# A change to a kernel

A Trainium2 kernel in Tile. Each change is traced through the code before it is run; then its result is given, and at the end why.

## The inputs

From the reference program:

~~~python
D_MODEL = 1024
BATCH = 1
SEQ = 256
DEPTH = 1
D_CONV = D_MODEL // 2
D_POOL = D_MODEL // 2
D_SC = D_MODEL // 2
CONV_A_K = 31
SC_K = 3
POOL_WINDOWS = (2, 4, 8, 16)
N_POOL_GROUPS = len(POOL_WINDOWS)
POOL_GROUP_DIM = D_POOL // N_POOL_GROUPS
POOL_OUT_DIM = D_MODEL // N_POOL_GROUPS
MAX_WINDOW = max(POOL_WINDOWS)
N_BRANCH = 3
PROJ_SPLITS = (D_CONV, 2 * D_CONV, 2 * D_CONV + D_POOL, 2 * D_CONV + D_POOL + D_SC,
               2 * D_CONV + D_POOL + 2 * D_SC, 2 * D_CONV + D_POOL + 3 * D_SC)
D_IN_PROJ = 2 * D_CONV + D_POOL + 3 * D_SC + N_BRANCH * D_MODEL
N_MEM = 256
XATTN_HEADS = 4
XATTN_HEAD_DIM = D_MODEL // XATTN_HEADS
MOE_GROUPS = 4
EXPERTS_PER_GROUP = 4
N_EXPERTS = MOE_GROUPS * EXPERTS_PER_GROUP
EXPERT_TOP_K = 2
D_EXPERT = D_MODEL // 4
EPS = 1e-6
GRID_W = 64
ATT_HEADS = 8
ATT_KV_HEADS = 2
ATT_HEAD_DIM = 64
ATT_Q_DIM = ATT_HEADS * ATT_HEAD_DIM
ATT_KV_DIM = ATT_KV_HEADS * ATT_HEAD_DIM
ATT_BLOCK = 128
ROPE_THETA = 10000.0
X_HEADS = 4
def setup_inputs(seed=0):
    out = dict(first_inputs(seed))
    for name, value in second_inputs(seed + 1).items():
        if name != "x":
            out[name + "_2"] = value
    return out
def setup_inputs(seed=0):
    import zlib
    import numpy as np
    out = dict(_drawn_inputs(seed))
    spreads = {}
    factors = {'pool_scale': 3.448,
     'norm_x_g': 8.0,
     'norm_mem_g': 3.503,
     'b_rg': 28.109,
     'b_re': 22.265,
     'q_norm_g_2': 8.0,
     'k_norm_g_2': 6.54,
     'conv_b_2': 3.912,
     'hg_lb_2': 2.778,
     'hg_out_norm_g_2': 3.006}
    for name, (base, spread) in spreads.items():
        noise = np.random.default_rng([zlib.crc32(name.encode()), seed]).standard_normal(out[name].shape)
        drawn = base * np.exp(spread * noise) if base else spread * noise
        out[name] = jnp.asarray(drawn.astype(out[name].dtype))
    for name, factor in factors.items():
        out[name] = (out[name] * factor).astype(out[name].dtype)
    return out
~~~

## The kernel

This version passes the check below. Parts that the changes do not touch are left out, as marked.

~~~python
import copy
from contextlib import ExitStack, contextmanager
import numpy as np
import concourse.bacc as bacc
import concourse.bass as bass
import concourse.tile as tile
from concourse import mybir
from concourse.bass_utils import run_bass_kernel_spmd
F32 = mybir.dt.float32
F32R = mybir.dt.float32r
U8 = mybir.dt.uint8
AF = mybir.ActivationFunctionType
# ... lines 13 to 15 left out
P = 128
T = 256
D = 1024
EPS = 1e-6
PE = ("pe", None)
# ... lines 21 to 32 left out
    def both(name, groups, turn, rows=np.arange(1024)):
# ... lines 34 to 94 left out
VOFF = {}
# ... lines 96 to 102 left out
        self.hi, self.lo, self.nk = hi, lo, nk
# ... lines 104 to 120 left out
        self.pe, self.on, self.done, self.busy = False, None, False, False
# ... lines 122 to 129 left out
class Clock:
    LAG = 0.13
    def __init__(self):
        self.free = {"pe": 0.0, "dve": 0.0, "act": 0.0, "dma": 1.7}
        self.log, self.last, self.func = {}, 0.0, None
    @staticmethod
    def span(ap):
        row = ap.ap[0][0]
        lo = ap.offset % row
        return ap.tensor.name, lo, lo + sum(s * (n - 1) for s, n in ap.ap[1:]) + 1
    def when(self, reads, writes=(), eng=None):
        t = 0.0
        for aps, every in ((reads, False), (writes, True)):
            for ap in aps:
                name, lo, hi = self.span(ap)
# ... lines 145 to 148 left out
    def issue(self, eng, cost, reads, writes, lag=0.0):
        end = max(self.free[eng], self.when(reads, writes, eng)) + cost
        self.free[eng] = end
        end += lag
        for ap in writes:
            name, lo, hi = self.span(ap)
# ... lines 155 to 157 left out
        for ap in reads:
            name, lo, hi = self.span(ap)
# ... lines 160 to 196 left out
class Net:
    BANKS, MORE = 4, 6
    HI, LO, STG = 4, 3, 6
# ... lines 200 to 206 left out
        self.V = Engine(self.c, tc.nc.vector, "dve")
        self.S = Engine(self.c, tc.nc.scalar, "act")
# ... lines 209 to 213 left out
        self.big = pool("big", 8)
# ... lines 215 to 221 left out
        self.live, self.held = [], {}
        self.pieces, off = [], 0
        for name, _, rows, cols in PLAN:
# ... lines 225 to 231 left out
    def name(self, s):
        self.uid += 1
        return f"{s}{self.uid}"
    def tile(self, pool, shape, dt, tag, bufs):
        t = pool.tile(shape, dt, tag=tag, name=self.name(tag), bufs=bufs)
        name, ring = t.tensor.name, self.rings.setdefault((id(pool), tag), [])
        if len(ring) >= bufs:
            busy = self.busy() if tag == "b" else {x.tensor.name for x in self.kept.get(tag, {}).values()}
            old = min([x for x in ring if x not in busy] or ring, key=self.c.used)
            self.c.born(name, self.c.used(old))
            ring.remove(old)
        ring.append(name)
        return t
# ... lines 245 to 259 left out
    def t8(self, dt=F32):
        return self.tile(self.big, [P, 8, T], dt, "t8", 8)
# ... lines 262 to 267 left out
    def row(self, tag, bufs=1, pool=None):
        return self.tile(pool or self.sml, [P, T], F32, tag, bufs)
    def vec(self, name, i, n=1):
        o, _ = VOFF[name]
# ... lines 272 to 278 left out
    def spawn(self, gen, prio):
        t = Task(gen, prio, self.now)
        self.tasks.append(t)
        self.tasks.sort(key=lambda x: x.prio)
        return t
# ... lines 284 to 295 left out
        at = t.at()
# ... lines 297 to 301 left out
    def wait(*ts):
        yield None, lambda: max(t.ready for t in ts) if all(t.done for t in ts) else None
# ... lines 304 to 323 left out
    def room(self, tag, bufs):
# ... lines 325 to 327 left out
    def split_weight(self, eng, n, src):
# ... lines 329 to 334 left out
        else:
            lo = self.tile(self.wsp, [P, 1024], F32R, "wlo", self.LO)[:, :w]
# ... lines 337 to 346 left out
    def cost(self, n):
        name, nk, nc, _ = self.pieces[n]
        return nk * nc / 1024 * (1.3 if name.startswith("w_e") else 2.7)
    def load(self, most=1 << 30):
        while self.n_dma < min(len(self.pieces), most):
            _, nk, nc, off = self.pieces[self.n_dma]
# ... lines 353 to 366 left out
        for _ in range(n):
# ... lines 368 to 375 left out
        at = c.when([], [out])
# ... lines 377 to 392 left out
    def need(self, t, until=None):
# ... lines 394 to 413 left out
    def drain(self, *ts):
        for t in ts:
            self.need(t)
    def bank(self, n=1):
        def free():
            if len(self.live) + n > self.banks:
                return None
            ring, busy = self.rings.get((id(self.ps), "b"), []), self.busy()
            idle = sorted(self.c.used(x) for x in ring if x not in busy)
            k = n - 1 - (8 - len(ring))
            return 0.0 if k < 0 else idle[k] if k < len(idle) else None
        yield "pe", free
        bs = [self.bank_tile() for _ in range(n)]
        return bs[0] if n == 1 else bs
    def acquire(self, tag, n, most):
        yield None, lambda: 0.0 if self.held.get(tag, 0) + n <= most else None
        self.held[tag] = self.held.get(tag, 0) + n
# ... lines 431 to 441 left out
    def unbank(self, *bs):
        for b in bs:
            self.live.remove(b.tensor.name)
    def gtile(self):
        self.banks = self.BANKS
        room = lambda: len(self.busy()) <= 6
# ... lines 448 to 454 left out
        for _ in range(n):
# ... lines 456 to 466 left out
    def take(self, name):
        nm, nk, ncol, _ = self.pieces[self.used]
# ... lines 469 to 472 left out
        hi, lo = self.whi.pop(self.used), self.wlo.pop(self.used)
# ... lines 474 to 479 left out
        at = self.c.when(aps, out)
        while at > self.now + 0.1 and self.advance():
            pass
    def mm(self, out, lhsT, rhs, start, stop):
        n = size(rhs)
        slow = rhs.dtype == F32
        self.c.issue("pe", max(0.107 if slow else 0.027, 0.0022 + n * (4 if slow else 1) / 2400.0), [lhsT, rhs], [out])
        self.nc.tensor.matmul(out, lhsT, rhs, start=start, stop=stop, skip_group_check=True)
    def transpose(self, out, in_, ident):
        self.c.issue("pe", 0.213, [in_], [out])
        self.nc.tensor.transpose(out, in_, ident)
# ... lines 491 to 493 left out
        for _ in range(npc):
# ... lines 495 to 524 left out
        for _ in range(npc):
# ... lines 526 to 544 left out
        return Act(*[self.tile(p, [P, 2, T], F32R, "ea", 6) for _ in range(2)], nk)
# ... lines 546 to 553 left out
    def split_gain(self, act, x, gain, k):
        self.S.activation(act.hi[:, k], x[:, k], AF.Copy, scale=gain)
        self.V.scalar_tensor_tensor(act.lo[:, k], x[:, k], gain, act.hi[:, k], op0=ALU.mult, op1=ALU.subtract)
# ... lines 557 to 563 left out
        self.S.activation(s, ms, AF.Abs_reciprocal_sqrt, bias=self.eps if eps is None else eps)
        return s
    def newton(self, out, ms, w, seed, eps=EPS):
        a = self.small(w)
        self.V.scalar_tensor_tensor(a, ms, eps, seed, op0=ALU.add, op1=ALU.mult)
        self.V.scalar_tensor_tensor(a, a, -0.5, seed, op0=ALU.mult, op1=ALU.mult)
        self.V.scalar_tensor_tensor(out, a, 1.5, seed, op0=ALU.add, op1=ALU.mult)
# ... lines 571 to 598 left out
    def rms(self, tiles, r, rc=None):
        b = yield from self.bank()
        for n, acc in enumerate(tiles):
# ... lines 602 to 613 left out
        self.unbank(b)
    def memory(self, mem, gname, act, r=None, rc=None):
        m, st = self.t8(), self.Sum(self, "macc")
        self.dma(self.nc.sync, m, mem)
        def parts():
# ... lines 619 to 624 left out
            if r is not None:
                for k in range(0, 8, 2):
                    st.add(m[:, k:k + 2])
                    yield
        t = self.spawn(parts(), 2)
        act.dep = [t] * 8
        return (self.rms_task(st, t, None, rc, 2), self.rms_task(st, t, r, None, 6)) if r is not None else t
    def k_proj(self, name, act, g, kT, rt, r):
        ps = self.lin(name, act)
        def ev():
            yield from self.wait(rt)
# ... lines 636 to 639 left out
    def v_proj(self, name, act, g, v, rt, rc):
        ps = self.lin_tok(name, act)
        def ev():
            yield from self.wait(rt)
# ... lines 644 to 647 left out
    def softmax(self, ps, scale, nscale):
        nb, sm, rs = [self.col(2, "smx", 16) for _ in range(3)]
        self.V.tensor_reduce(nb, ps, axis=AX.X, op=ALU.max)
        self.V.tensor_mul(nb, nb, nscale)
        p = self.t2("prob", 4, self.ph[0])
# ... lines 653 to 658 left out
        for i in range(2):
            self.V.tensor_scalar(p[:, i], p[:, i], rs[:, i:i + 1], None, op0=ALU.mult)
        return p
    def scales(self, rt, rc, by):
        sc = [self.col(2, "scl", 4) for _ in range(2)]
        def gen():
            yield from self.wait(rt)
            for t, b in zip(sc, (by, -by)):
                self.V.tensor_scalar(t, rc, b, None, op0=ALU.mult)
        return self.spawn(gen(), 0), sc
    def transpose_p(self, p):
        b = yield from self.bank()
        bt = b.rearrange("p (a t) -> p a t", a=2)
        for m in range(2):
            for i in range(2):
                self.transpose(bt[:, m, i * P:(i + 1) * P], p[:, i, m * P:(m + 1) * P], self.ident)
        pT = self.t2("probT", 2, self.ph[0])
        yield
        self.S.copy(pT, bt)
        self.unbank(b)
        return pT
    def xhead(self, h, q, kT, v, out, deps, vdep, sc):
        yield from self.wait(*deps)
        yield from self.acquire("prob", 1, 4)
        b = yield from self.bank()
# ... lines 684 to 688 left out
        p = yield from self.softmax(s, *sc)
        self.unbank(b)
# ... lines 691 to 694 left out
        b = yield from self.bank()
# ... lines 696 to 703 left out
        self.unbank(b)
    def xattn(self, name, act, rt, rc, kT, v, kdep, vdep, fill):
        out = self.new_act()
        self.warm(AF.Exp)
        sct, sc = self.scales(rt, rc, 1.0 / 16)
        def ev(q, ps):
            for s in self.PAIRS:
                self.S.copy(q[:, s], ps[:, s])
                yield
        for g in range(2):
# ... lines 714 to 716 left out
            for h in (2 * g, 2 * g + 1):
                t = self.spawn(self.xhead(h, q, kT, v, out, (qd, kdep[g], sct), vdep, sc), 1)
# ... lines 719 to 721 left out
    def consts(self):
# ... lines 723 to 743 left out
        self.ident = c[:, 0:128]
# ... lines 745 to 751 left out
    def warm_up(self):
        b = self.bank_tile()
        for _ in range(self.WARM):
            self.mm(b[:, :P], self.ones1024, self.ones1024, True, True)
        self.unbank(b)
# ... lines 757 to 760 left out
    def late_consts(self):
# ... lines 762 to 765 left out
        m32 = self.t8().rearrange("p a t -> p (a t)")[:, :7 * P].rearrange("p (l t) -> p l t", l=7)
        self.dma(nc.sync, m32, a["masks"])
        nc.gpsimd.tensor_copy(self.masks, m32)
    def router_gain(self):
        yield None, lambda: self.c.when([self.wr32])
        for k in range(8):
            self.V.tensor_scalar(self.wr[:, k], self.wr32[:, k], self.vec("norm_ffn_g", k), None, op0=ALU.mult)
# ... lines 773 to 777 left out
    def mixer(self, raw, rt, r, act, keys, values):
        V, S = self.V, self.S
# ... lines 780 to 782 left out
        def a_ev(g, ps):
            yield from self.wait(rt)
# ... lines 785 to 797 left out
        conv = self.spawn(self.conv_a(apad, a_done, aact), 5)
# ... lines 799 to 802 left out
        def c_ev(g, ps):
            s = self.t2("ev", 2)
            S.copy(s, ps[:, 0:2])
# ... lines 806 to 812 left out
        def conv_c():
            for b in range(4):
                yield from self.wait(*c_done[:b // 2 + 1])
# ... lines 816 to 818 left out
                for j in (1, 2):
                    V.scalar_tensor_tensor(cc[:, b], cpad[:, b, j:j + T], wj(j), cc[:, b],
                                           op0=ALU.mult, op1=ALU.add)
                yield
        cconv = self.spawn(conv_c(), 1)
        cact = self.new_act(4)
        ps = self.lin(w, act)
        def cb_ev(ps):
            yield from self.wait(cconv)
            for g, s in enumerate(self.PAIRS):
# ... lines 829 to 832 left out
        def gates(n=2):
# ... lines 834 to 838 left out
            for _ in range(n):
# ... lines 840 to 844 left out
        merged = [self.v4() for _ in range(2)]
        mdep = [None, None]
        def c_out(g, ps):
            yield from self.wait(g2[g][1])
# ... lines 849 to 854 left out
        bands = self.t8().rearrange("p a t -> p (a t)")[:, :1536].rearrange("p (b t) -> p b t", b=4)
        self.dma(self.nc.sync, bands, self.a["bands"])
        ps = self.lin_tok(w, act)
        u = self.ph[0].tile([P, 2, 512], F32, name="u")
        def u_ev(ps):
            for i in range(2):
                S.copy(u[:, i], ps[i])
# ... lines 862 to 864 left out
        def pool_task():
            yield from self.wait(ud)
            for g in range(2):
                b = yield from self.bank()
# ... lines 869 to 875 left out
                self.unbank(b)
                yield
        pt = self.spawn(pool_task(), 1)
        g1 = gates()
        self.need(pt)
        def p_out(g, ps, dep):
            yield from self.wait(g1[g][1], dep)
            for s in self.PAIRS:
                t = self.t2()
                for i in range(2):
                    m = s.start + i
                    V.scalar_tensor_tensor(t[:, i], ps[:, m], self.vec("pool_scale", 4 * g + m),
                                           g1[g][0][:, m], op0=ALU.mult, op1=ALU.mult)
# ... lines 889 to 891 left out
        for g in range(2):
            ps = self.gtile()
            (whi, wlo), = self.take("w_pool_grp")
            for m in range(4):
                ms, k = slice(m * P, (m + 1) * P), 2 * g + m // 2
                self.mm(ps[:, m], whi[:, ms], pact.hi[:, k], m % 2 == 0, False)
                self.mm(ps[:, m], whi[:, ms], pact.lo[:, k], False, False)
# ... lines 899 to 905 left out
        def a_out(g, ps):
            yield from self.wait(g0[g][1], mdep[g])
            ts = [self.t2("ev", 2) for _ in self.PAIRS]
# ... lines 909 to 911 left out
            for j, (t, s) in enumerate(zip(ts, self.PAIRS)):
# ... lines 913 to 915 left out
            for j, t in enumerate(ts):
# ... lines 917 to 920 left out
        self.drain(*[t for t in mact.dep[4:5]])
        return mact
    def conv_a(self, apad, done, aact):
        V, S = self.V, self.S
        acc = self.v4()
        for g in range(2):
            yield from self.wait(done[g])
# ... lines 928 to 932 left out
            for j in range(1, 31):
                for b in bs:
                    V.scalar_tensor_tensor(acc[:, b], apad[:, b, j:j + T], w(b, j), acc[:, b],
                                           op0=ALU.mult, op1=ALU.add)
# ... lines 937 to 939 left out
        b = yield from self.bank()
# ... lines 941 to 946 left out
        st = self.Sum(self, "macc")
        for s in self.PAIRS:
            st.add(acc[:, s])
        yield PE
        self.mean_bc(var, st.acc, self.ones512)
# ... lines 952 to 954 left out
        self.unbank(b)
        yield
        for i in range(4):
            V.scalar_tensor_tensor(acc[:, i], acc[:, i], self.vec("ln_a_g", i), rl, op0=ALU.mult, op1=ALU.mult)
            S.activation(acc[:, i], acc[:, i], AF.Silu, bias=self.vec("ln_a_b", i))
            yield
        for g, s in enumerate(self.PAIRS):
            self.split(aact, 2 * g, 2, acc[:, s])
            yield
    def residual(self, name, act, gname, turn=0):
        nxt = self.new_act() if gname else None
        st = self.Sum(self)
        ts = []
        def ev(g, ps):
# ... lines 969 to 976 left out
            for j in range(2):
                k = 4 * g + 2 * j
                st.add(self.x[:, k:k + 2])
                yield
        both = self.lin_both(name, act, turn) if turn else None
        for g in range(2):
            ps = next(both) if turn else self.lin(name, act)
            ts.append(self.evac(ev(g, ps), nxt, range(4 * g, 4 * g + 4)))
        return nxt, st, ts
    def rms_task(self, st, after, r, rc=None, prio=0):
        def gen():
            if after is not None:
                yield from self.wait(after)
                self.warm(AF.Abs_reciprocal_sqrt)
            yield from self.rms(st.tiles, r, rc)
        return self.spawn(gen(), prio)
    def pc(self, w):
        return self.col(2 * w, "rt", 24).rearrange("p (i e) -> p i e", i=2)
    def first_max(self, src):
        V = self.V
        b4 = lambda t: t.to_broadcast([P, 2, 4])
        mx, oh, im = self.pc(1), self.pc(4), self.pc(1)
        V.tensor_reduce(mx, src, axis=AX.X, op=ALU.max)
        V.tensor_tensor(oh, src, b4(mx), op=ALU.is_ge)
        V.tensor_mul(oh, oh, self.idx4[:, None, :].to_broadcast([P, 2, 4]))
        V.tensor_reduce(im, oh, axis=AX.X, op=ALU.max)
        V.tensor_tensor(oh, oh, b4(im), op=ALU.is_equal)
        return mx, oh
    def route(self, rc, sel):
        V, S = self.V, self.S
        bank = yield from self.bank()
        lg = bank[:, 0:40].rearrange("p (i e) -> p i e", i=2)
# ... lines 1009 to 1014 stand in the diff
        for i in range(2):
            V.scalar_tensor_tensor(l[:, i], lg[:, i], rc[:, i:i + 1], self.br, op0=ALU.mult, op1=ALU.add)
        mg, ohg = self.first_max(l[:, :, 0:4])
        yield PE
        rkp = bank[:, 64:72].rearrange("p (i g) -> p i g", i=2)
        cnt = bank[:, 72:76]
        self.mm(rkp[:, 0], self.tri, ohg[:, 0], False, True)
        self.mm(rkp[:, 1], self.ones, ohg[:, 0], False, False)
        self.mm(rkp[:, 1], self.tri, ohg[:, 1], False, True)
        for i in range(2):
            self.mm(cnt, self.ones, ohg[:, i], False, i == 1)
        eg, sg = self.pc(4), self.pc(1)
        V.tensor_sub(eg, l[:, :, 0:4], b4(mg))
        S.activation(eg, eg, AF.Exp)
        le = l[:, :, 4:20].rearrange("p i (g e) -> p i g e", g=4)
        pr = self.t1(32).rearrange("p (i g e) -> p i g e", i=2, g=4)
        for i in range(2):
            V.tensor_mul(pr[:, i], le[:, i], ohg[:, i, :, None].to_broadcast([P, 4, 4]))
        ls = self.pc(4)
        for i in range(2):
# ... lines 1035 to 1041 left out
        V.tensor_reduce(rk, rm, axis=AX.X, op=ALU.add)
        for g in range(4):
            for i in range(2):
                V.tensor_scalar(sel[:, i, g], self.iota, rk[:, i], ohg[:, i, g:g + 1],
                                op0=ALU.is_equal, op1=ALU.mult)
        self.routed = (ohg, rk)
        yield
        cm = self.pc(1)
        V.tensor_reduce(cm[:, 0], cnt, axis=AX.X, op=ALU.max)
        V.tensor_copy(self.most, cm[:, 0])
        self.unbank(bank)
        V.tensor_reduce(sg, eg, axis=AX.X, op=ALU.add)
        l2 = self.pc(4)
        V.scalar_tensor_tensor(l2, oh1, -3.0e38, ls, op0=ALU.mult, op1=ALU.add)
        _, oh2 = self.first_max(l2)
        V.tensor_add(oh1, oh1, oh2)
        V.tensor_mul(ex, ex, oh1)
        V.tensor_reduce(s2, ex, axis=AX.X, op=ALU.add)
        V.tensor_mul(s2, s2, sg)
        V.reciprocal(s2, s2)
        sv = self.col(16).rearrange("p (i e) -> p i e", i=2)
# ... lines 1063 to 1074 stand in the diff
        self.V.scalar_tensor_tensor(s, h[:, T:2 * T], sc[:, 1 + e:2 + e], s, op0=ALU.mult, op1=ALU.mult)
        yield PE
        for j in range(2):
            self.transpose(h[:, j * P:(j + 1) * P], s[:, j * P:(j + 1) * P], self.ident)
        yield
# ... lines 1080 to 1087 stand in the diff
            self.mm(h, xh[:, k], wlo, False, False)
            self.mm(h, xl[:, k], whi, False, k == nk - 1)
            k += 1
        return k
    def down_mm(self, y, ea, k, whi, wlo, first, last):
        for half in range(2):
            o, cs = y[half], slice(half * 512, (half + 1) * 512)
            self.mm(o, ea[0][:, k], whi[:, cs], first, False)
            self.mm(o, ea[0][:, k], wlo[:, cs], False, False)
            self.mm(o, ea[1][:, k], whi[:, cs], False, last)
    def overflow(self, xh, xl, loads):
        V, S = self.V, self.S
        p = self.ph[0]
        ohg, rk = self.routed
        past = p.tile([P, 2, 1], F32, name="past")
# ... lines 1103 to 1112 stand in the diff
            V.tensor_sub(lo, s, hi)
            return hi, lo
        for g in range(4):
            sel = p.tile([P, 2, P], F32R, tag="osel", name=self.name("osel"))
            selT = p.tile([P, T], F32R, tag="oselT", name=self.name("oselT"))
            for i in range(2):
                V.tensor_scalar(sel[:, i], self.iota, past[:, i], ohg[:, i, g:g + 1], op0=ALU.is_equal, op1=ALU.mult)
            b = bank()
# ... lines 1121 to 1129 stand in the diff
                self.gather_split(xg[:, 0, k], xg[:, 1, k], b, k)
            y = gt().flat
            for e in range(4):
                h, k = bank(), 0
                ups, downs = loads[4 * g + e]
                for n in ups:
# ... lines 1136 to 1148 stand in the diff
                V.tensor_sub(yt[:, 1, cs], y[half], yt[:, 0, cs])
            for half in range(2):
                o = gt()
                for m in range(4):
                    for c in range(2):
                        d = (4 * half + m) * P
                        self.mm(o[:, m], yt[:, c, d:d + P], selT, c == 0 and m % 2 == 0, c == 1)
                for s in self.PAIRS:
                    k = slice(4 * half + s.start, 4 * half + s.stop)
                    V.tensor_add(self.x[:, k], self.x[:, k], o[:, s])
    def gather(self, out, xh, xl, sel, k):
        for n, (xp, i) in enumerate([(xp, i) for i in range(2) for xp in (xh, xl)]):
            self.mm(out, xp[:, i, k * P:(k + 1) * P], sel[:, i], n == 0, n == 3)
    def gather_split(self, hi, lo, ps, k):
        g = self.vec("norm_ffn_g", k)
        self.S.activation(hi, ps, AF.Copy, scale=g)
        self.V.scalar_tensor_tensor(lo, ps, g, hi, op0=ALU.mult, op1=ALU.subtract)
    def moe(self, st, xdone, fill):
        V, S = self.V, self.S
        p = self.ph[0]
        rc = self.col(2, "rc", 2)
        rt = self.rms_task(st, xdone[1], None, rc)
        xh, xl = [self.t8(F32R).rearrange("p a t -> p (a t)").rearrange("p (i d) -> p i d", i=2) for _ in range(2)]
        sel = p.tile([P, 2, 4, P], F32R, name="sel")
        sc = p.tile([P, 4, 8], F32, name="sc")
        self.most = p.tile([P, 1], mybir.dt.int32, name="most")
        def xtok():
            for half in range(2):
                yield from self.wait(xdone[half])
                for i in range(2):
                    b = yield from self.bank()
                    for j in range(4):
                        self.transpose(b[:, j * P:(j + 1) * P], self.x[:, half * 4 + j, i * P:(i + 1) * P], self.ident)
                    yield
                    cs = slice(half * 512, half * 512 + 512)
                    S.copy(xh[:, i, cs], b)
                    V.tensor_sub(xl[:, i, cs], b, xh[:, i, cs])
                    self.unbank(b)
                    yield
        def routing():
# ... lines 1189 to 1197 stand in the diff
        loads = [(of("w_e_gu", e), of("w_e_down", e)) for e in range(16)]
        ET = mybir.EngineType
        most = self.nc.values_load(self.most[0:1, 0:1], engines=[ET.PE, ET.Activation, ET.DVE, ET.SP],
                                   min_val=0, max_val=T)
        clock = copy.deepcopy(self.c.__dict__)
        with self.phase("ovf"):
            with self.tc.If(most > P):
                self.overflow(xh, xl, loads)
# ... lines 1206 to 1243 stand in the diff
            gs = slice(g * P, (g + 1) * P)
            (h,), k = self.gbanks(1), 0
            for _ in range(4):
                for wb in self.take("w_e_gu"):
                    self.settle(wb + (xgh[:, k, gs], xgl[:, k, gs]), [h])
                    k = self.up_mm(h, xgh[:, :, gs], xgl[:, :, gs], [wb], k)
                    self.run()
            ea = self.new_ea()
            t = self.groups[-1][1] = self.spawn(self.expert_hidden(h, sc[:, g], e % 4, ea), 0)
            return ea, t
        def combine(g, y, after):
            yt = self.t8(F32R).rearrange("p a t -> p (a t)").rearrange("p (c d) -> p c d", c=2)
            for j in range(2):
                cs = slice(j * 512, j * 512 + 512)
                S.copy(yt[:, 0, cs], y[j])
                V.tensor_sub(yt[:, 1, cs], y[j], yt[:, 0, cs])
                yield
            for m in range(8):
                if m % 4 == 0:
                    yield "pe", lambda: 0.0 if after is None else after.ready if after.done else None
                for c in range(2):
                    self.mm(dn[m // 2][:, m % 2], yt[:, c, m * P:(m + 1) * P], selT[:, g],
# ... lines 1266 to 1268 left out
        for e in range(16):
            (ea, t), nxt = nxt, hidden(e + 1) if e < 15 else None
# ... lines 1271 to 1277 left out
            for k in range(2):
                (whi, wlo), = self.take("w_e_down")
                self.settle((whi, wlo, ea[0][:, k], ea[1][:, k]), y)
                self.down_mm(y, ea, k, whi, wlo, e % 4 == 0 and k == 0, e % 4 == 3 and k == 1)
                self.run()
            if e % 4 == 3:
                last = own[1] = self.spawn(combine(e // 4, y, last), 0)
# ... lines 1285 to 1287 left out
    def block1(self):
        x = self.x
        self.dma(self.nc.sync, self.vecs, self.a["vecs"])
        for i, (k, n) in enumerate(((0, 2), (2, 2), (4, 4))):
# ... lines 1292 to 1294 left out
        raw, act, st, r = self.new_act(), self.new_act(), self.Sum(self), self.row("r", 2)
        def parts():
            for k in range(0, 8, 2):
# ... lines 1298 to 1300 left out
                st.add(x[:, k:k + 2])
                yield
        def start():
            yield from self.wait(rt)
            late = None
            for k in range(0, 8, 2):
                h = self.t2()
                for i in range(2):
                    self.V.scalar_tensor_tensor(h[:, i], x[:, k + i], self.vec("norm_mix_g", k + i), r,
                                                op0=ALU.mult, op1=ALU.mult)
# ... lines 1311 to 1316 left out
        pt = self.spawn(parts(), 1)
        raw.dep = [pt] * 8
        rt = self.rms_task(st, pt, r, None, 1)
        act.dep = [self.spawn(start(), 1)] * 8
        rm, rmc = self.row("rm"), self.col(2, "rmc", 1)
        vd, kd, mt, tl = [], [], [], []
        def keys(load):
# ... lines 1324 to 1328 left out
            self.spawn(self.router_gain(), 9)
            tl.extend((self.t8(), self.t8().rearrange("p a t -> p (a t)").rearrange("p (i d) -> p i d", i=2)))
# ... lines 1331 to 1336 left out
        act, st, xd = self.residual("w_o", mact, "norm_x_g", 4)
        rc = self.col(2, "rc", 2)
        rt = self.rms_task(st, xd[1], None, rc)
        self.show("x1", x)
        with self.phase("xattn", t4=2):
            o = self.xattn("w_xq", act, rt, rc, tl[1], tl[2], kd, vd, values)
            self.drain(*o.dep)
# ... lines 1344 to 1346 left out
        _, st, xd = self.residual("w_xo", o, None)
        self.show("x2", x)
        self.kT2 = self.t8()
        def fill2():
            self.kd2 = [self.k_proj("w_xkv_2", mem2, g, self.kT2, self.mt2[1], self.rm2) for g in range(2)]
        with self.phase("moe"):
            dn = self.moe(st, xd, fill2)
        return dn
    def between(self, dn):
        V, x = self.V, self.x
# ... lines 1357 to 1359 left out
        st, sg = self.Sum(self), self.Sum(self, "macc")
        r, rc, rf = self.row("r", 2), self.col(2, "rc", 2), self.row("rl")
        def first():
# ... lines 1363 to 1369 left out
            for j in range(4):
                k = 2 * j
                st.add(x[:, k:k + 2])
# ... lines 1373 to 1375 left out
            b, c = bs = yield from self.bank(2)
            self.mean_bc(b[:, :T], st.acc, self.ones1024)
            self.mean_bc(c[:, :T], sg.acc, self.ones1024)
            yield
            def mix(o, w):
                m = self.small(w)
                V.tensor_scalar(m, b[:, o:o + w], EPS, None, op0=ALU.mult)
# ... lines 1383 to 1385 left out
            self.mean_col(b[:, T:T + 2], st.acc)
# ... lines 1387 to 1391 left out
        def second():
            yield from self.wait(t)
# ... lines 1394 to 1397 left out
            self.unbank(*bs)
        def scale():
            yield from self.wait(t2)
            for k in range(8):
                V.scalar_tensor_tensor(x[:, k], x[:, k], self.vec("norm_f_g", k), rf, op0=ALU.mult, op1=ALU.mult)
                yield
        t = self.spawn(first(), 0)
        t2 = self.spawn(second(), 1)
        act.dep = [t] * 8
        self.xt = self.spawn(scale(), 8)
        return act, t, t2, r, rc
    def mixer2(self, act, rt, rct, r, rc):
        V, S = self.V, self.S
# ... lines 1411 to 1416 left out
        def bounds():
# ... lines 1418 to 1424 left out
            V.tensor_scalar(lbm, lb, -1.0, 1.0, op0=ALU.mult, op1=ALU.add)
            yield
        bt = self.spawn(bounds(), 3)
        p = self.ph[0]
        w = "w_in_2"
        f, kk, qq = [self.t8().rearrange("p (d a) t -> p d a t", d=2) for _ in range(3)]
# ... lines 1431 to 1434 left out
        def f_ev(d, ps):
            yield from self.wait(rt, bt)
# ... lines 1437 to 1440 left out
            for b in range(4):
                V.tensor_scalar(f[:, d, b], f[:, d, b], lbm[:, d, b:b + 1], lb[:, d, b:b + 1],
                                op0=ALU.mult, op1=ALU.add)
# ... lines 1444 to 1452 left out
        def a_ev(ps):
            for s in self.PAIRS:
                S.copy(qa[:, s], ps[:, s])
# ... lines 1456 to 1460 left out
        def k_ev(ps):
            yield from self.wait(rt)
# ... lines 1463 to 1467 left out
        heads = self.spawn(self.gqa(qa, ka, vt, deps, sqs, rct, rc), 2)
        deps["f"] = [self.evac(f_ev(d, self.lin(w, act))) for d in range(2)]
        deps["q"] = self.evac(mul_r(q, self.lin(w, act), AF.Silu))
        deps["hg"] = hg = self.spawn(self.hgrn(f, kk, qq, q, vt, sg, deps), 1)
        def v_ev(g, ps):
            yield from self.wait(rct)
# ... lines 1474 to 1478 left out
        def g_ev(ps):
            yield from self.wait(deps["k"])
# ... lines 1481 to 1498 left out
    def gqa(self, qa, ka, vt, deps, sqs, rt, rc):
        V, S = self.V, self.S
        rq, rk = self.v4(), self.row("rk", 1, self.ph[0])[:, None]
        self.pairs, self.mact = [], None
        def pair(b):
            yield from self.acquire("prob", 2, 4)
            bs = yield from self.bank(2)
            sc = [x.rearrange("p (a t) -> p a t", a=2) for x in bs]
            probs = []
            for j in range(2):
                rows = slice(64 * j, 64 * j + 64)
                for i in range(2):
                    self.mm(sc[j][:, i], rq[rows, b, i * P:(i + 1) * P], rk[rows, 0], i == 0, True)
            yield
            for j in range(2):
                p = yield from self.softmax(sc[j], *[t[:, :, b, j] for t in qs])
                probs.append(p)
                self.unbank(bs[j])
                yield
            yield None, lambda: 0.0 if len(deps["v"]) == 2 else None
            yield from self.wait(*deps["v"])
# ... lines 1520 to 1526 left out
            ob = yield from self.bank()
# ... lines 1528 to 1534 left out
            S.copy(qa[:, b], o)
            self.unbank(ob)
            yield None, lambda: None if self.mact is None else 0.0
            mact = self.mact
            S.copy(mact.hi[:, b], qa[:, b])
            V.tensor_sub(mact.lo[:, b], qa[:, b], mact.hi[:, b])
            mact.mark(b)
        yield from self.wait(deps["a"], rt)
        b = yield from self.bank()
# ... lines 1544 to 1548 left out
        qs = [self.col(16).rearrange("p (i b j) -> p i b j", i=2, b=4) for _ in range(2)]
        fl = [t.rearrange("p i b j -> p i (b j)") for t in qs]
        rb = rc[:, :, None].to_broadcast([P, 2, 8])
# ... lines 1552 to 1554 left out
        self.unbank(b)
# ... lines 1556 to 1558 left out
        V.tensor_scalar(fl[0], r3, 1.0 / 8, None, op0=ALU.mult)
        V.tensor_scalar(fl[1], r3, -1.0 / 8, None, op0=ALU.mult)
        yield
        swap = [i ^ 1 for i in range(32)]
        for n in range(0, 4, 2):
# ... lines 1564 to 1566 left out
            V.scalar_tensor_tensor(y, x, self.vec("q_norm_g_2", 0), self.bc(self.cos, 2), op0=ALU.mult, op1=ALU.mult)
            V.scalar_tensor_tensor(sw, sw, self.vec("q_norm_sw", 0), self.bc(self.sin, 2), op0=ALU.mult, op1=ALU.mult)
            V.tensor_add(y, y, sw)
            yield
        yield from self.wait(deps["k"])
        sq = self.t2("sq", 2)[:, 0]
        S.activation(sq, ka, AF.Square)
        b = yield from self.bank()
# ... lines 1575 to 1578 left out
        self.unbank(b)
        V.scalar_tensor_tensor(ka, ka, self.vec("k_norm_g_2", 0), rr, op0=ALU.mult, op1=ALU.mult)
# ... lines 1581 to 1585 left out
        self.pairs = [self.spawn(pair(b), 2) for b in range(4)]
    def hgrn(self, f, kk, qq, q, vt, sg, deps):
        V, S = self.V, self.S
        flat = lambda t: t.rearrange("p a t -> p (a t)")
        yield from self.wait(*deps["f"], deps["q"])
# ... lines 1591 to 1593 left out
        at = self.t8().rearrange("p (i n) t -> p i n t", i=2)
# ... lines 1595 to 1606 left out
        def prod(lhs, rhs):
            b = yield from self.bank()
# ... lines 1609 to 1613 left out
        for i in range(2):
            b, bt = yield from prod(lambda n: ds(xs, n, i), lambda n: ds(flat(q), n, i))
            yield
            S.copy(at[:, i, :, i * P:(i + 1) * P], bt)
            self.unbank(b)
        gv = f.rearrange("p d a t -> p d (a t)")
        ga = self.ph[0].tile([P, 2, 512], F32, name="ga")
        def mix(h):
            xs = self.t4()
            S.copy(halves(xs, h)[0], halves(kf, h)[0])
            S.copy(halves(xs, h)[1], halves(kb, h)[1])
# ... lines 1625 to 1627 left out
        for n_, h in enumerate(LEVELS):
# ... lines 1629 to 1631 left out
            bch = lambda ap: ap[:, :, None].to_broadcast([P, nb, h])
# ... lines 1633 to 1647 left out
            for i in range(2):
                dst, (b, bt) = at[:, i, :, i * P:(i + 1) * P], banks[i]
                if h < 32:
                    V.copy_predicated(dst, self.masks[:, n_, None, :].to_broadcast([P, 4, P]), bt)
                else:
                    for j in range(P // h):
                        c = (j ^ 1) * h
                        S.copy(dst[j * h:(j + 1) * h, :, c:c + h], bt[j * h:(j + 1) * h, :, c:c + h])
                self.unbank(b)
            yield
        for si in range(2):
# ... lines 1659 to 1661 left out
            S.copy(at[:, si, :, (1 - si) * P:(2 - si) * P], bt)
            self.unbank(b)
        yield None, lambda: None if self.mact is None else 0.0
        mact = self.mact
        def tail(n):
            bb = yield from self.bank()
# ... lines 1668 to 1677 left out
            self.unbank(bb)
            mb = yield from self.bank()
# ... lines 1680 to 1682 left out
            self.unbank(mb)
            V.scalar_tensor_tensor(o, o, self.vec("hg_out_norm_g_2", 0), rr, op0=ALU.mult, op1=ALU.mult)
            self.split(mact, 4 + n, 2, o)
        yield from self.wait(*deps["v"], self.sgd)
        self.tails = [self.spawn(tail(n), 1) for n in (0, 2)]
    def squared(self, st, y, banks, gname):
        V, S = self.V, self.S
# ... lines 1690 to 1692 left out
        for k, b in banks:
            st.add(b, keep="acc" if k == 6 else "sq" if k == 4 and len(banks) == 2 else None)
            yield
            for i in range(2):
                if end:
                    V.tensor_scalar(y[:, k + i], b[:, i], self.vec(gname, k + i), None, op0=ALU.mult)
# ... lines 1699 to 1701 left out
    def lin_post(self, name, act, gname, gnext, fill=None, col=False, together=False):
        y, st = self.t8(), self.Sum(self, "macc")
# ... lines 1704 to 1708 left out
    def post(self, y, st, after, gnext, fill=None, col=False):
        V, x = self.V, self.x
# ... lines 1711 to 1715 left out
        def fin():
            yield from self.wait(rt, after)
# ... lines 1718 to 1763 left out
    def ffn(self, act, rt, r):
        V, S = self.V, self.S
        def hidden(i, ps, ea):
            yield from self.wait(rt)
# ... lines 1768 to 1786 left out
        def group(i):
            ps = self.lin("w_up_2", act)
            ea = self.new_act(2)
# ... lines 1790 to 1793 left out
        for i in range(0, 22, 2):
            if i < 18:
                ahead.append(group(i + 4))
            ea = ahead.pop(0)
# ... lines 1798 to 1801 left out
        y, st = self.t8(), self.Sum(self, "macc")
# ... lines 1803 to 1806 left out
    def block2(self, dn, out):
# ... lines 1808 to 1822 left out
        with self.phase("xattn2", t4=2):
            o = self.xattn("w_xq_2", act, rt, rc, self.kT2, v, self.kd2, vd, fill)
            self.drain(*o.dep)
        act, rt, r = self.lin_post("w_xo_2", o, "post_x_g_2", "pre_ffn_g_2")
        self.show("x6", self.x)
        with self.phase("ffn", t4=2, pad=2, padw=258):
            y, st, t = self.ffn(act, rt, r)
# ... lines 1830 to 1910 left out
~~~

## The check

Each version is built for the chip and then run in the instruction-level simulator with its race detector on. The run must end, and the outputs must be finite and agree with the reference within bounds. A version can fail by a data race, a semaphore race, a deadlock, NaN or inf, wrong values, a read of memory that it has not written, or a refusal by the build. The simulator fills memory that was never written with NaN and refuses most reads of bytes that still belong to an earlier tile. Tile gives a tile its slot at its first write; tiles of one tag take their slots in the order in which the code first writes them, while other ready work may be reordered; a deadlock over slots is found when the kernel is built.

## Change 1, to the kernel above

~~~diff
--- before.py
+++ after.py
@@ -1009,6 +1009,8 @@
         for k in range(8):
             for i in range(2):
                 self.mm(lg[:, i], self.x[:, k, i * P:(i + 1) * P], self.wr[:, k], i == 0 and k == 0, k == 7)
+            if k % 2 and k < 7:
+                yield PE
         l = self.t1(40).rearrange("p (i e) -> p i e", i=2)
         b4 = lambda t: t.to_broadcast([P, 2, 4])
         yield
@@ -1063,12 +1065,14 @@
         V.tensor_copy(sv[:, :, 0:1], rc[:, :, None])
         V.tensor_mul(sv[:, :, 1:5], ex, b4(s2))
         self.sv = sv
-    def slot_scalars(self, out, bank, sel, g):
-        o = bank[:, g * 8:g * 8 + 5]
-        for i in range(2):
-            self.mm(o, sel[:, i].bitcast(F32), self.sv[:, i, 0:5], i == 0 and g == 0, i == 1)
-        self.V.tensor_copy(out, o)
-        self.V.tensor_scalar(out[:, 1:5], out[:, 1:5], out[:, 0:1], None, op0=ALU.mult)
+    def slot_scalars(self, out, bank, sels):
+        n = len(sels)
+        b = bank[:, :8 * n].rearrange("p (g e) -> p g e", g=n)[:, :, 0:5]
+        for g, sel in enumerate(sels):
+            for i in range(2):
+                self.mm(b[:, g], sel[:, i].bitcast(F32), self.sv[:, i, 0:5], i == 0 and g == 0, i == 1)
+        self.V.tensor_copy(out[:, :, 0:5], b)
+        self.V.tensor_mul(out[:, :, 1:5], out[:, :, 1:5], out[:, :, 0:1].to_broadcast([P, n, 4]))
     def expert_hidden(self, h, sc, e, ea):
         s = self.tile(self.ph[0], [P, T], F32, "hs", 2)
         self.S.activation(s, h[:, 0:T], AF.Silu, scale=sc[:, 0:1])
@@ -1080,8 +1084,8 @@
         hv = h[:, :T].rearrange("p (j t) -> p j t", j=2)
         self.S.copy(ea[0], hv)
         self.V.tensor_sub(ea[1], hv, ea[0])
-    def new_ea(self):
-        return [self.tile(self.ph[0], [P, 2, P], F32R, "mea", 4) for _ in range(2)]
+    def new_ea(self, bufs=4):
+        return [self.tile(self.ph[0], [P, 2, P], F32R, "mea", bufs) for _ in range(2)]
     def up_mm(self, h, xh, xl, wb, k, nk=8):
         for whi, wlo in wb:
             self.mm(h, xh[:, k], whi, k == 0, False)
@@ -1103,10 +1107,11 @@
         V.tensor_scalar(past, rk, float(-P), None, op0=ALU.add)
         bank = lambda: self.ps.tile([P, 512], F32, tag="b", name=self.name("b_"))
         gt = lambda: Group([bank() for _ in range(2)])
+        wide = lambda dt: self.big.tile([P, 8, T], dt, tag="t8", name=self.name("o"), bufs=8)
         def load(n):
-            s = p.tile([P, 1024], F32, tag="ost", name=self.name("ost"))
-            hi = p.tile([P, 1024], F32R, tag="ohi", name=self.name("ohi"))
-            lo = p.tile([P, 1024], F32R, tag="olo", name=self.name("olo"))
+            s = wide(F32).rearrange("p a t -> p (a t)")[:, :1024]
+            hl = wide(F32R).rearrange("p a t -> p (a t)")
+            hi, lo = hl[:, :1024], hl[:, 1024:]
             off = self.pieces[n][3]
             self.nc.sync.dma_start(s, self.a["wstream"][off:off + P * 1024].rearrange("(p w) -> p w", p=P))
             S.copy(hi, s)
@@ -1121,9 +1126,10 @@
             for i in range(2):
                 self.transpose(b[:, i * P:(i + 1) * P], sel[:, i].bitcast(F32), self.ident)
             S.copy(selT, b[:, :T])
-            sc = p.tile([P, 8], F32, tag="osc", name=self.name("osc"))[:, 0:5]
-            self.slot_scalars(sc, bank(), sel, 0)
-            xg = p.tile([P, 2, 8, P], F32R, tag="oxg", name=self.name("oxg"))
+            sc = p.tile([P, 1, 8], F32, tag="osc", name=self.name("osc"))
+            self.slot_scalars(sc, bank(), [sel])
+            sc = sc[:, 0, 0:5]
+            xg = wide(F32R).rearrange("p a t -> p (a t)").rearrange("p (c k t) -> p c k t", c=2, k=8)
             for k in range(8):
                 b = bank()[:, :P]
                 self.gather(b, xh, xl, sel, k)
@@ -1136,13 +1142,13 @@
                     hi, lo = load(n)
                     k = self.up_mm(h, xg[:, 0], xg[:, 1], [(hi[:, c * 512:(c + 1) * 512], lo[:, c * 512:(c + 1) * 512])
                                                            for c in range(2)], k)
-                ea = self.new_ea()
+                ea = self.new_ea(2)
                 for _ in self.expert_hidden(h, sc, e, ea):
                     pass
                 for k in range(2):
                     hi, lo = load(downs[k])
                     self.down_mm(y, ea, k, hi, lo, e == 0 and k == 0, e == 3 and k == 1)
-            yt = p.tile([P, 2, 1024], F32R, tag="oy", name=self.name("oy"))
+            yt = wide(F32R).rearrange("p a t -> p (a t)").rearrange("p (c d) -> p c d", c=2)
             for half in range(2):
                 cs = slice(half * 512, half * 512 + 512)
                 S.copy(yt[:, 0, cs], y[half])
@@ -1189,9 +1195,36 @@
             yield from self.wait(rt)
             yield from self.route(rc, sel)
         xt, ro = self.spawn(xtok(), 1), self.spawn(routing(), 0)
+        selT = p.tile([P, 4, T], F32R, name="selT")
+        xgh, xgl = [p.tile([P, 8, 4 * P], F32R, name=n) for n in ("xgh", "xgl")]
+        def scalars():
+            yield from self.wait(ro)
+            b = yield from self.bank()
+            self.slot_scalars(sc, b, [sel[:, :, g] for g in range(4)])
+            self.unbank(b)
+        def selt():
+            yield from self.wait(ro)
+            for j in range(2):
+                b = yield from self.bank()
+                for g in range(2):
+                    for i in range(2):
+                        self.transpose(b[:, g * T + i * P:g * T + (i + 1) * P], sel[:, i, 2 * j + g].bitcast(F32),
+                                       self.ident)
+                yield
+                S.copy(selT[:, 2 * j:2 * j + 2], b.rearrange("p (g t) -> p g t", g=2))
+                self.unbank(b)
+        def gathers(k):
+            yield from self.wait(ro, xt)
+            b = yield from self.bank()
+            self.gather(b, xh, xl, sel.rearrange("p i g s -> p i (g s)"), k)
+            yield
+            self.gather_split(xgh[:, k], xgl[:, k], b, k)
+            self.unbank(b)
+        gd = [self.spawn(gathers(k), 1) for k in range(8)]
+        sct, sT = self.spawn(scalars(), 2), self.spawn(selt(), 3)
         self.warm(AF.Exp)
         fill()
-        self.drain(ro, xt)
+        self.drain(ro, xt, *gd, sct, sT)
         while self.tasks:
             self.need(self.tasks[0])
         of = lambda nm, e: [i for i, x in enumerate(PLAN) if x[:2] == (nm, e)]
@@ -1206,38 +1239,10 @@
         self.c.__dict__.update(clock)
         self.lend(self.LEND)
         with self.phase("moe1"):
-            return self.experts(xh, xl, sel, sc)
-    def experts(self, xh, xl, sel, sc):
+            return self.experts(xgh, xgl, sc, selT)
+    def experts(self, xgh, xgl, sc, selT):
         V, S = self.V, self.S
-        p = self.ph[0]
-        selT = p.tile([P, 4, T], F32R, name="selT")
-        xgh, xgl = [p.tile([P, 8, 4 * P], F32R, name=n) for n in ("xgh", "xgl")]
-        def scalars():
-            b = yield from self.bank()
-            for g in range(4):
-                self.slot_scalars(sc[:, g, 0:5], b, sel[:, :, g], g)
-            self.unbank(b)
-        def selt():
-            for j in range(2):
-                b = yield from self.bank()
-                for g in range(2):
-                    for i in range(2):
-                        self.transpose(b[:, g * T + i * P:g * T + (i + 1) * P], sel[:, i, 2 * j + g].bitcast(F32),
-                                       self.ident)
-                yield
-                S.copy(selT[:, 2 * j:2 * j + 2], b.rearrange("p (g t) -> p g t", g=2))
-                self.unbank(b)
-        def gathers(k):
-            b = yield from self.bank()
-            self.gather(b, xh, xl, sel.rearrange("p i g s -> p i (g s)"), k)
-            yield
-            self.gather_split(xgh[:, k], xgl[:, k], b, k)
-            self.unbank(b)
-        gd = [self.spawn(gathers(k), 1) for k in range(8)]
-        sct = self.spawn(scalars(), 2)
-        sT = self.spawn(selt(), 3)
         self.warm(AF.Silu)
-        self.drain(*gd, sct, sT)
         dn = [self.bank_now().rearrange("p (a t) -> p a t", a=2) for _ in range(4)]
         def hidden(e):
             g = e // 4
~~~

### Trace

1. The diff, hunk by hunk.
- Hunk 1 (`route`): adds `yield PE` after k = 1, 3, 5 inside the router's matmul chain into `lg`.
- Hunk 2 (`slot_scalars`): takes a list `sels`, views the bank as `[P, n, 5]`, and does one copy and one broadcast `tensor_mul` for all groups.
- Hunk 3 (`new_ea`): gains a `bufs` argument for tag "mea".
- Hunk 4 (`overflow.load`): `s`, `hi`, `lo` move from tags "ost", "ohi", "olo" into the "t8" ring of `self.big` (8 slots, `[P, 8, T]`).
- Hunk 5: `osc` becomes `[P, 1, 8]`; `xg` moves to "t8".
- Hunk 6: overflow calls `new_ea(2)`; `yt` moves to "t8".
- Hunk 7 (`moe`): `selT`, `xgh`, `xgl` and the tasks `scalars`, `selt`, `gathers` move in front of the `If`, with waits on `ro` and `xt`.
- Hunk 8: `experts` loses those blocks and its `drain`.

2. Hunk 1: can another task's `start=True` matmul clear the bits of `lg` in mid-chain? `route` holds its bank from `yield from self.bank()` until `self.unbank(bank)`, and any task that runs at the yield takes a bank tile of its own. The Trainium skill, "PSUM — Partial Sum Buffer", states that a first matmul clears the bits only of the bank that holds its output. The flags are unchanged: k=0, i=0 starts; k=0, i=1 overwrites columns 20:40 on cleared bits; later k accumulate. The Trainium skill, "TensorE: Matmul & The Clock Gate", gives matmuls program order at start and end, so the chain survives the interleaving.

3. Hunk 2, indices. For n = 4, `bank[:, :32]` becomes `[P, 4, 8]`, cut to `0:5`: g=0 columns 0:5, g=1 8:13, g=3 24:29, equal to the old `g * 8:g * 8 + 5`. Only g=0, i=0 starts; g=1..3 overwrite at i=0 on cleared bits and add at i=1. The copy reads exactly those 20 columns, so no unwritten PSUM is read. `tensor_mul` reads columns 1:5 and column 0 of `out`, both just written, and writes 1:5 only; both inputs are SBUF from partition 0. Columns 5:8 of `sc` stay unwritten, and `expert_hidden` reads `sc[:, 0:1]` and `sc[:, 1 + e:2 + e]` with e at most 3, so column 4 is the highest. For n = 1 the view is `[P, 1, 5]` into `osc`, then `sc[:, 0, 0:5]`, the shape the callee had before.

4. Hunks 3 and 6: do two `bufs` values meet on one tag? `new_ea` draws from `self.ph[0]`; overflow runs under `self.phase("ovf")`, `hidden` under `self.phase("moe1")`. The body of `phase` is left out; `overflow` opens with `p = self.ph[0]` under its own phase, which points to separate pools. With 2 slots, e=0 takes both. At e=1, `S.copy(ea[0], hv)` needs the slot whose last readers are the `down_mm` matmuls of e=0, which depend on nothing from e=1. The wait is backward only.

5. Hunks 4 to 6, shapes. A "t8" tile is 2048 elements per partition. `s` is the first 1024, filled wholly by the DMA in F32 with no cast on the sync queue. `hi` is 0:1024, `lo` is 1024:2048 of one F32R tile; `S.copy(hi, s)` precedes `V.tensor_sub(lo, s, hi)`, disjoint ranges. `xg` is 2 × 8 × 128 = 2048 and `yt` is 2 × 1024 = 2048. All fit exactly, and every part is written before it is read.

6. Do enough "t8" slots remain inside the `If`? Tiles written before it and still read in or after it hold slots: `xh` and `xl` (read by the overflow `gather`), `self.kT2` (written by `fill2`, read in `block2`). That is 3. The allocations of `self.x` and `mem2` are left out. Inside, the least need is `xg`, `s` and `hl` together, 3 slots. Run g=0: `xg` is held through the last `up_mm` of e=3; each load takes `s` (freed by `tensor_sub`) and `hl` (freed by six matmuls per piece). The next load's `s` waits only on earlier readers. `yt` is first written after the last `down_mm`, when `xg`, `s` and `hl` are all done. For g=1, `xg` can take any freed slot. So 3 held plus 3 needed is 6 of 8, and the ring stalls only if unseen tiles hold three more. In the passing code `combine` takes its `yt` from the ring after the `If`; that proves one free slot, not three.

7. Does the move release `xh` and `xl` differently? Before, their last readers were `gathers` after the `If`; now they are the overflow matmuls inside it. Whether the branch runs depends on `most > P`, and `b_rg` is scaled by 28.109, so an uneven routing over 128 tokens is plausible. Both cases need the release to follow the block; Tile generates releases from all accessors. How a skipped block settles its semaphores, the Trainium skill does not say. The block already had last reads of outer tiles in `ohg` and `rk`, whose printed readers end in `overflow`.

8. Hunk 7, writers before readers. `gathers` waits on `ro` and `xt`, which write `sel`, `xh`, `xl`. `scalars` waits on `ro`, whose last statement is `self.sv = sv`, so `self.sv` exists and is written. `selt` reads `sel` after `ro`. The removed `drain` returns as `self.drain(ro, xt, *gd, sct, sT)`. `overflow` changes `self.x` only, which the moved tasks do not read, and it does not overwrite `sel`, `sc` or `self.sv`; its own `sel` and `sc` are "osel" and "osc". The results are the same on either side of the `If`.

9. PSUM banks: the new tasks each wait first, then hold one bank across one yield and unbank. They now run beside the groups of `fill()`; `bank` admits a task only while `len(self.live) + n <= self.banks`, and no moved task waits while holding a bank. `route` unbanks before it ends, so no cycle forms.

10. Space, per partition. Live during the `If` now: `selT` 4096 bytes, `xgh` and `xgl` 16384 each, 36864 in all. Leaving the "ovf" pool: "ost", "ohi", "olo" 4096 each, "oxg" and "oy" 8192 each, 28672 per buffer, plus two "mea" slots of 1024. With one buffer per tag the net growth there is 6144 bytes. In "moe1" the total is unchanged, since those three tiles were live there before. `self.lend(self.LEND)` and the pool sizes are left out, so the total cannot be formed.

11. Weighing. No printed line gives a wrong value, an unwritten read or an unordered access. The possible faults are a slot deadlock on "t8" (step 6) and a refusal for space (step 10), both resting on lines left out. The riskiest new access is `load` drawing `s` and `hl` while `xg` is held; it is closed by `bufs=8` against six counted slots, with every slot wait pointing backward. The version is expected to pass.

Verdict before the run: it passes the check (chance of passing: 66 in 100).

### Result

The version deadlocked.

~~~text
DeadlockException: Deadlock detected!
Tile o584_4161 (needed by I-4144, BassTileConditionalBlock from kernel.py::1237) is waiting for a slot of tag 't8' of pool 'big' (bufs=8); only 3 of that tag's slots are held (by t8505_3650, t8507_3655, t8508_3656), but this control-flow block can't start until as many are free as its body uses.
If the tiles on a line above must be live at the same time, raise bufs= for their tag or give some of them another tag.
  line 1911, in kernel: with tile.TileContext(nc) as tc:
~~~

## Trying a fix

The message says the conditional block `tc.If(most > P)` starts only when as many `t8` slots are free as its body uses. Three of 8 are held: likely `self.kT2` (t8505), then `xh` and `xl` (t8507, t8508), one `rc` uid between. Five remain. The change's `wide` makes a fresh `t8` tile on every call: two per `load`, plus `xg` and `yt` for each of four groups, so the body likely counts all 8. Step 6 let slots turn over inside the block, but as many as its body uses must be free at its start. `xh` and `xl` cannot leave first, since `gather` in the body reads them. A repair can cap the body at five tiles of its own: four made once in `overflow` and rewritten. Private tags would undo the move.

~~~diff
--- before.py
+++ after.py
@@ -1108,9 +1108,10 @@
         bank = lambda: self.ps.tile([P, 512], F32, tag="b", name=self.name("b_"))
         gt = lambda: Group([bank() for _ in range(2)])
-        wide = lambda dt: self.big.tile([P, 8, T], dt, tag="t8", name=self.name("o"), bufs=8)
+        wide = lambda dt: self.big.tile([P, 8, T], dt, tag="t8", name=self.name("o"), bufs=8).rearrange("p a t -> p (a t)")
+        xg = wide(F32R).rearrange("p (c k t) -> p c k t", c=2, k=8)
+        raw, hl = wide(F32), wide(F32R)
+        yt = wide(F32R).rearrange("p (c d) -> p c d", c=2)
         def load(n):
-            s = wide(F32).rearrange("p a t -> p (a t)")[:, :1024]
-            hl = wide(F32R).rearrange("p a t -> p (a t)")
-            hi, lo = hl[:, :1024], hl[:, 1024:]
+            s, hi, lo = raw[:, :1024], hl[:, :1024], hl[:, 1024:]
             off = self.pieces[n][3]
             self.nc.sync.dma_start(s, self.a["wstream"][off:off + P * 1024].rearrange("(p w) -> p w", p=P))
@@ -1130,5 +1131,4 @@
             self.slot_scalars(sc, bank(), [sel])
             sc = sc[:, 0, 0:5]
-            xg = wide(F32R).rearrange("p a t -> p (a t)").rearrange("p (c k t) -> p c k t", c=2, k=8)
             for k in range(8):
                 b = bank()[:, :P]
@@ -1149,5 +1149,4 @@
                     hi, lo = load(downs[k])
                     self.down_mm(y, ea, k, hi, lo, e == 0 and k == 0, e == 3 and k == 1)
-            yt = wide(F32R).rearrange("p a t -> p (a t)").rearrange("p (c d) -> p c d", c=2)
             for half in range(2):
                 cs = slice(half * 512, half * 512 + 512)
~~~

The body now makes four `t8` tiles: `xg`, `raw`, `hl` and `yt`. With three held that is seven of 8, so the block can start. Each rewrite waits for the earlier readers through the tracked accesses, and those readers never depend on the later write. No new space is taken. What the deadlock may have hidden is a refusal for space, since `selT`, `xgh` and `xgl` now lie beside the overflow pool, whose limits are left out. Chance of passing: 74 in 100.

The patched version passed the check.

The run confirms that four tiles, made once in `overflow`, let the block start, and that the space which the forecast feared suffices; it shows nothing of a chip, where the patched version was not run. The patch cures the fault for the check and keeps the move to `t8`. Its price is added order: with one `raw` and one `hl`, each load's DMA and split wait for earlier readers. No message shows whether `most > P` held in the run, so the pass bears out the build but need not have executed the rewritten tiles; their order rests on the printed code. The names given to the held tiles, and all 8 as the body's demand, stay guesses.

## Why change 1 failed

The deciding rule follows from the message: when outer tiles hold some of a tag's slots, an `If` body that allocates more tiles under that tag than are free before the block starts can keep the block from starting, whatever its instructions release inside. Before the change, the tags "ost", "ohi", "olo", "oxg" and "oy" protected these lines: no tile outside the block held their slots, so outer `t8` tiles could not hold the block back.

On a chip. The build stops while the instructions are being ordered, so no program exists and nothing reaches a chip.

The trace in hindsight. Step 6 reached the right tag and counted the 3 held slots correctly, then went wrong: "So 3 held plus 3 needed is 6 of 8, and the ring stalls only if unseen tiles hold three more." It assumed, unchecked, that an `If` body takes slots one by one as straight-line code does, so that the least live set is the demand. Its remark that `combine` "proves one free slot" says nothing of the slots free at the `If`: in the passing code `gathers` is the last reader of `xh` and `xl` and comes before `combine`, so `yt` may take one of their slots.

Given the rule at entry, which only the message states, the printed code was enough to see the danger: `wide` is called 200 times over the four groups, on a tag of which `self.kT2`, which the body does not use, also holds a slot.

Step 11 is false three times. The deadlock did not rest "on lines left out", and "`bufs=8` against six counted slots" does not close it. Nor is "every slot wait pointing backward": the block waits at entry for slots whose tiles are released only after it. The 6144 bytes of step 10 recount correctly, and the refusal for space that it left open did not come: the patched version keeps `selT`, `xgh` and `xgl` live across the `If` and builds. Step 9 has a slip without effect: `scalars` holds its bank across no yield.

To carry over. When a change makes a `tc.If` body allocate from a tag that outer tiles which the body does not use also hold (here `self.kT2`), count the tiles that the body first writes under that tag, up to `bufs`, and compare them with the slots free at entry, not with the body's least live set. An outer tile that is read inside or after the block keeps its slot.
